# A change to a kernel

A Trainium2 kernel in Tile. Each change is traced through the code before it is run; then its result is given, and at the end why.

## The reference

~~~python
import jax, jax.numpy as jnp
from jax import lax
import numpy as np
D_MODEL = 1024
BATCH = 1
SEQ = 1024
DEPTH = 1
GRID_W = 64
D_MIX = D_MODEL
D_CONV = D_MIX // 2
D_ATTN = D_MIX - D_CONV
HEAD_DIM = 64
N_HEADS = D_ATTN // HEAD_DIM
CONV_WIDTH = 31
NA_ROWS = 8
NA_COLS = 16
D_FF = -(-8 * D_MODEL // (3 * 256)) * 256
D_IN = 2 * D_CONV + 3 * D_ATTN
EPS = 1e-6
kernel_name = "hybrid_conformer_conv_neighbourhood_attn_block"
def rms_norm(x, g):
    xf = x.astype(jnp.float32)
    y = xf * lax.rsqrt(jnp.mean(xf * xf, axis=-1, keepdims=True) + EPS)
    return (y * g.astype(jnp.float32)).astype(x.dtype)
def layer_norm(x, g, b):
    xf = x.astype(jnp.float32)
    mu = jnp.mean(xf, axis=-1, keepdims=True)
    xc = xf - mu
    y = xc * lax.rsqrt(jnp.mean(xc * xc, axis=-1, keepdims=True) + EPS)
    return (y * g.astype(jnp.float32) + b.astype(jnp.float32)).astype(x.dtype)
def conformer_conv(a, gate, dw_kernel, dw_bias, ln_g, ln_b):
    u = a * jax.nn.sigmoid(gate)
    pad = CONV_WIDTH // 2
    y = lax.conv_general_dilated(
        u, dw_kernel[:, None, :], window_strides=(1,), padding=[(pad, pad)],
        dimension_numbers=("NWC", "WIO", "NWC"), feature_group_count=u.shape[-1])
    y = y + dw_bias
    y = layer_norm(y, ln_g, ln_b)
    return jax.nn.silu(y)
def neighbourhood_attention(q, k, v, rpb):
    B, S, H, Dh = q.shape
    rows = S // GRID_W
    kh = min(NA_ROWS, rows)
    kw = NA_COLS
    qg = q.reshape(B, rows, GRID_W, H, Dh)
    kg = k.reshape(B, rows, GRID_W, H, Dh)
    vg = v.reshape(B, rows, GRID_W, H, Dh)
    cols = jnp.arange(GRID_W)
    col_start = jnp.clip(cols - kw // 2, 0, GRID_W - kw)
    col_idx = col_start[:, None] + jnp.arange(kw)[None, :]
    col_bias_idx = col_idx - cols[:, None] + (NA_COLS - 1)
    scale = Dh ** -0.5
    def row_block(r):
        row_start = jnp.clip(r - kh // 2, 0, rows - kh)
        q_r = lax.dynamic_index_in_dim(qg, r, axis=1, keepdims=False)
        k_rows = lax.dynamic_slice_in_dim(kg, row_start, kh, axis=1)
        v_rows = lax.dynamic_slice_in_dim(vg, row_start, kh, axis=1)
        k_win = k_rows[:, :, col_idx]
        v_win = v_rows[:, :, col_idx]
        s = jnp.einsum("bqhd,brqchd->bhqrc", q_r, k_win,
                       preferred_element_type=jnp.float32) * scale
        row_bias_idx = row_start + jnp.arange(kh) - r + (NA_ROWS - 1)
        bias = rpb[:, row_bias_idx][:, :, col_bias_idx]
        s = s + jnp.transpose(bias, (0, 2, 1, 3))[None].astype(jnp.float32)
        p = jax.nn.softmax(s, axis=(-2, -1))
        return jnp.einsum("bhqrc,brqchd->bqhd", p.astype(v_win.dtype), v_win)
    out = lax.map(row_block, jnp.arange(rows))
    return jnp.moveaxis(out, 0, 1).reshape(B, S, H * Dh)
def setup_inputs(seed: int = 0) -> dict:
    key = jax.random.key(seed)
    ks = jax.random.split(key, 16)
    f32 = jnp.float32
    n = lambda k, shape, s: (jax.random.normal(k, shape, f32) * s).astype(f32)
    return {
        "x": n(ks[0], (BATCH, SEQ, D_MODEL), 1.0),
        "norm1_g": 1.0 + n(ks[1], (DEPTH, D_MODEL), 0.02),
        "w_in": n(ks[2], (DEPTH, D_MODEL, D_IN), D_MODEL ** -0.5),
        "q_norm_g": 1.0 + n(ks[3], (DEPTH, HEAD_DIM), 0.02),
        "k_norm_g": 1.0 + n(ks[4], (DEPTH, HEAD_DIM), 0.02),
        "rpb": n(ks[5], (DEPTH, N_HEADS, 2 * NA_ROWS - 1, 2 * NA_COLS - 1), 0.1),
        "dw_kernel": n(ks[6], (DEPTH, CONV_WIDTH, D_CONV), CONV_WIDTH ** -0.5),
        "dw_bias": n(ks[7], (DEPTH, D_CONV), 0.02),
        "conv_ln_g": 1.0 + n(ks[8], (DEPTH, D_CONV), 0.02),
        "conv_ln_b": n(ks[9], (DEPTH, D_CONV), 0.02),
        "w_out": n(ks[10], (DEPTH, D_MIX, D_MODEL), D_MIX ** -0.5),
        "norm2_g": 1.0 + n(ks[11], (DEPTH, D_MODEL), 0.02),
        "w_gate": n(ks[12], (DEPTH, D_MODEL, D_FF), D_MODEL ** -0.5),
        "w_up": n(ks[13], (DEPTH, D_MODEL, D_FF), D_MODEL ** -0.5),
        "w_down": n(ks[14], (DEPTH, D_FF, D_MODEL), D_FF ** -0.5),
    }
def reference(x, norm1_g, w_in, q_norm_g, k_norm_g, rpb, dw_kernel, dw_bias,
              conv_ln_g, conv_ln_b, w_out, norm2_g, w_gate, w_up, w_down):
    B, S, _ = x.shape
    splits = [D_CONV, 2 * D_CONV, 2 * D_CONV + D_ATTN, 2 * D_CONV + 2 * D_ATTN]
    for l in range(DEPTH):
        h = rms_norm(x, norm1_g[l])
        z = h @ w_in[l]
        a, gate, q, k, v = jnp.split(z, splits, axis=-1)
        conv_out = conformer_conv(a, gate, dw_kernel[l], dw_bias[l],
                                  conv_ln_g[l], conv_ln_b[l])
        q = rms_norm(q.reshape(B, S, N_HEADS, HEAD_DIM), q_norm_g[l])
        k = rms_norm(k.reshape(B, S, N_HEADS, HEAD_DIM), k_norm_g[l])
        v = v.reshape(B, S, N_HEADS, HEAD_DIM)
        attn_out = neighbourhood_attention(q, k, v, rpb[l])
        mix = jnp.concatenate([conv_out, attn_out], axis=-1)
        x = x + mix @ w_out[l]
        h = rms_norm(x, norm2_g[l])
        x = x + (jax.nn.silu(h @ w_gate[l]) * (h @ w_up[l])) @ w_down[l]
    return x
_drawn_inputs = setup_inputs
def setup_inputs(seed=0):
    import zlib
    import numpy as np
    out = dict(_drawn_inputs(seed))
    spreads = {}
    factors = {'norm1_g': 5.151,
     'q_norm_g': 8.0,
     'k_norm_g': 8.0,
     'rpb': 5.783,
     'dw_bias': 11.391,
     'conv_ln_g': 19.796,
     'conv_ln_b': 19.197,
     'norm2_g': 4.093}
    for name, (base, spread) in spreads.items():
        noise = np.random.default_rng([zlib.crc32(name.encode()), seed]).standard_normal(out[name].shape)
        drawn = base * np.exp(spread * noise) if base else spread * noise
        out[name] = __import__('jax').numpy.asarray(drawn.astype(out[name].dtype))
    for name, factor in factors.items():
        out[name] = (out[name] * factor).astype(out[name].dtype)
    return out
~~~

## The kernel

This version passes the check below. Parts that the changes do not touch are left out, as marked.

~~~python
import numpy as np
import concourse.bass as bass
import concourse.tile as tile
from concourse import bacc, bass_utils, mybir
F32 = mybir.dt.float32
F32R = mybir.dt.float32r
AF = mybir.ActivationFunctionType
OP = mybir.AluOpType
PSUM = bass.MemoryType.PSUM
P = 128
D = 1024
S = 1024
KB = D // P
# ... lines 14 to 17 left out
FF = 2816
FB = FF // P
EPS = 1e-6
NEG = -1e30
GW = 64
AR = (11, 12)
SIDE = (16, 17, 18, 19, 20, 21, 22)
WIN = ((0, 23), (8, 31), (24, 31), (40, 24))
NCOL = (23, 31, 24)
def layout(v):
    f = {k: np.asarray(a)[0] for k, a in v.items()}
# ... lines 29 to 35 stand in the diff
        f["dw_kernel"].reshape(CW, 4, P).transpose(2, 1, 0).reshape(P, 4 * CW),
        f["dw_bias"].reshape(4, P).T,
        f["conv_ln_g"].reshape(4, P).T,
        f["conv_ln_b"].reshape(4, P).T,
        np.concatenate([f["q_norm_g"]] * 2)[:, None],
        np.concatenate([f["k_norm_g"]] * 2)[:, None],
        f["norm2_g"].reshape(KB, P).T,
    ], axis=1)
    xt = f["x"].T.reshape(4, 2, P, 2, 512).transpose(3, 0, 2, 1, 4)
    out = {
        "x": f["x"],
        "xp": f["x"].reshape(2, 8, 4, 16, D).transpose(4, 0, 2, 3, 1).reshape(KB, P, S),
        "xt": xt,
        "xa": np.concatenate([xt[0, 0, :, 0, :256], f["norm1_g"][:2 * P].reshape(2, P).T], axis=1),
# ... lines 50 to 56 stand in the diff
    }
    return {k: np.ascontiguousarray(a) for k, a in out.items()}
def body(tc, a):
    from contextlib import ExitStack
    with ExitStack() as ctx:
        build(ctx, tc, a)
def build(ctx, tc, a):
# ... lines 64 to 68 left out
    dr = ctx.enter_context(tc.tile_pool(name="dr", bufs=1, space=bass.MemoryType.DRAM))
    def T(tag, shape, bufs, name, dt=F32):
        return sb.tile(shape, dt, tag=tag, bufs=bufs, name=name)
    def G(name, dt=F32):
        return T("G", [P, 1024], 21, name, dt)
    def R(name):
        return T("R", [P, 1024], 4, name)
    def H(name, dt=F32):
        return T("H", [P, 4096], 7, name, dt)
# ... lines 78 to 84 stand in the diff
        return ps.tile([P, 512], F32, tag="tp", bufs=2, name=name)
    def cv(name):
        return ps.tile([P, 1024], F32, tag="cv", bufs=1, name=name)
    def split(hi, lo, src, sub=(pool,)):
        act.copy(hi, src)
        n = src.shape[-1] // len(sub)
        for i, eng in enumerate(sub):
            sl = slice(i * n, (i + 1) * n)
            eng.tensor_tensor(*[w[..., sl] for w in (lo, src, hi.bitcast(F32))], OP.subtract)
    def mac(acc, l, r, start, stop):
        (lh, ll), (rh, rl) = l, r
        pe.matmul(acc, lh, rh, start=start, stop=False, skip_group_check=True)
        pe.matmul(acc, lh, rl, start=False, stop=False, skip_group_check=True)
        pe.matmul(acc, ll, rh, start=False, stop=stop, skip_group_check=True)
    def lr(w):
        return w[:, :512], w[:, 512:]
    woven = []
    def weave():
        if woven:
            woven.pop(0)()
    def unravel():
        while woven:
# ... lines 107 to 109 left out
    def want(src, name, dst, sub=(pool,)):
        chunks.append((src, name, dst, sub))
    def issue():
        if pos[0] < len(chunks):
            src, name, _, _ = chunks[pos[0]]
            if pos[0] not in raws:
                raws[pos[0]] = R(name + "r")
            d = raws[pos[0]]
            if len(src.shape) == 3:
                d = d.rearrange("p (k m) -> p k m", k=src.shape[1])
            sl = slice(512 if name == "wk0" else 0, None)
            nc.sync.dma_start(d[:, sl], src[:, sl])
            pos[0] += 1
    def take(n=1, ahead=True):
        for _ in range(n):
            i = pos[1]
            while pos[0] <= i:
                issue()
            _, _, dst, sub = chunks[i]
            hi, lo = dst()
            split(hi, lo, raws.pop(i), sub)
# ... lines 131 to 133 left out
    def take_parts(jobs, n=4, sub=pool):
# ... lines 135 to 137 left out
        def part(o):
            sl = slice(o, o + w)
            split(hi[:, sl], lo[:, sl], raws[i][:, sl], (sub,))
            if o + w == 1024:
                raws.pop(i)
# ... lines 143 to 145 left out
    def g_pair(name, into):
        def dst():
            hl = (G(name + "h", F32R), G(name + "l", F32R))
# ... lines 149 to 174 left out
    def wo_dst(d, k0):
        def dst():
# ... lines 177 to 181 left out
            else:
                hl = (G(f"wo{d}{k0}h", F32R), G(f"wo{d}{k0}l", F32R))
# ... lines 184 to 194 left out
    def load_x(t):
        x_t[t] = G(f"x{t}")
        nc.sync.dma_start(x_t[t], a["x"][t * P:(t + 1) * P, :])
    def load_xt(h, kp, sl):
        if (h, kp) not in xr:
            xr[h, kp] = G(f"xt{h}{kp}").rearrange("p (k s) -> p k s", s=512)
        ks = slice(1, 2) if (h, kp, sl) == (0, 0, FIRST) else slice(0, 2)
        nc.sync.dma_start(xr[h, kp][:, ks, sl], a["xt"][h, kp][:, ks, sl])
    xr[0, 0] = G("xt00").rearrange("p (k s) -> p k s", s=512)
    raws[0] = R("wk0r")
    ones = ST("ones")[:, :P]
    ident = T("ident", [P, P], 1, "ident")
    par = T("par", [P, 154], 1, "par")
    one = T("one", [P, 1], 1, "one")
# ... lines 209 to 217 left out
    g1 = par[:, 0:8]
    dwk = par[:, 8:132].rearrange("p (c t) -> p c t", t=CW)
    dwb, lng, lnb = par[:, 132:136], par[:, 136:140], par[:, 140:144]
    qg, kg, g2 = par[:, 144:145], par[:, 145:146], par[:, 146:154]
    eps = T("eps", [P, 1], 1, "eps")
# ... lines 223 to 226 left out
    pool.memset(ones, 1.0)
    run_up = tp("up")
    for _ in range(9):
        pe.matmul(run_up[:, :P], ones, ones, start=True, stop=True)
    pool.affine_select(ident, ones, pattern=[[-1, P]], compare_op=OP.is_equal, fill=0.0,
                       base=0, channel_multiplier=1)
    qgs = T("qgs", [P, 1], 1, "qgs")
# ... lines 234 to 239 stand in the diff
        act.activation(sd, ss, AF.Sqrt, bias=eps, scale=scale)
        r = SM(name + "r", n)
        dve.reciprocal(r, sd)
        return r
    r1 = T("r1", [P, 8], 1, "r1")
    def h_split(h, k, sl):
        src, g = xr[h, k // 2][:, k % 2, sl], g1[:, k:k + 1]
        if (h, sl) == (0, FIRST) and k < 2:
            g = xa[:, 256 + k:257 + k]
            if k == 0:
                src = xa[:, :256]
        hi, lo = [w[:, k, sl] for w in hT[h]]
        act.activation(hi, src, AF.Copy, scale=g)
        dve.scalar_tensor_tensor(lo, src, g, hi.bitcast(F32), OP.mult, OP.subtract)
    def bn_sum(t, ss=None):
        st, mv = T("bn", [P, 2, 6], 2, f"sb{t}"), SM(f"sv{t}", 2)
        ss = SM(f"s1{t}", 1) if ss is None else ss
# ... lines 257 to 259 left out
        dve.scalar_tensor_tensor(ss, mv[:, 0:1], mv[:, 0:1], mv[:, 1:2], OP.mult, OP.add)
        return ss, 1.0
    def sq_sum(t, ss=None):
        ss = SM(f"s1{t}", 1) if ss is None else ss
# ... lines 264 to 267 left out
    def root1(t, ss, scale):
        n = ss.shape[-1]
        sd = SM(f"sd1{t}", n)
        act.activation(sd, ss, AF.Sqrt, bias=eps, scale=scale)
        dve.reciprocal(r1[:, t:t + n], sd)
    rb = []
    def r_rows(h):
        if not rb:
            rb.append(G("rb"))
# ... lines 277 to 280 left out
    def nat(n, t, bank=mm):
        z = bank(f"z{n}{t}")
        h, o = divmod(t * P, 512)
        for k in range(KB):
            mac(z, [q[:, k, o:o + P] for q in hT[h]],
                [q[:, (k % 2) * 512:(k % 2) * 512 + 512] for q in wn[n][k // 2]], k == 0, k == KB - 1)
# ... lines 287 to 293 left out
    def channel_sum(c):
        if c == 1:
            cs.append(G("cs"))
        if c > 0:
            pool.tensor_tensor(cs[0], u[0][0] if c == 1 else cs[0], u[c][0], OP.add)
    def sum_split(h):
        if h == 0:
            cr.extend([G("crh", F32R), G("crl", F32R), ST("onesr", F32R)[:, :P]])
            dve.tensor_scalar(cr[2], ident, 0.0, 1.0, op0=OP.mult, op1=OP.add)
        split(*[w[:, h * 512:(h + 1) * 512] for w in cr[:2] + cs])
    def conv_taps():
        for c in range(4):
            while len(u) <= c or not u[c][1]:
# ... lines 307 to 309 left out
            dve.tensor_scalar(acc, uc, dwk[:, c, 15:16], dwb[:, c:c + 1], op0=OP.mult, op1=OP.add)
            yield True
            for t in range(CW):
                if t != 15 and t not in SIDE:
                    o, i = span(t)
                    dve.scalar_tensor_tensor(acc[:, o], uc[:, i], dwk[:, c, t:t + 1], acc[:, o], OP.mult, OP.add)
                    yield True
            for _ in range(2 * len(SIDE)):
                if len(aside) <= c or not aside[c][1]:
                    side()
            dve.tensor_tensor(uc, acc, aside[c][0], OP.add)
# ... lines 321 to 323 left out
    def side_taps():
        for c in range(4):
            while len(u) <= c or not u[c][1]:
                yield
            uc = u[c][0]
            pa = G(f"pa{c}")
            aside.append([pa, False])
            for n, t in enumerate(SIDE):
                o, i = span(t)
                if n == 0:
                    pool.memset(pa[:, S - 1:], 0.0)
                    act.activation(pa[:, o], uc[:, i], AF.Copy, scale=dwk[:, c, t:t + 1])
                else:
                    pr = G(f"pr{c}{t}")
                    act.activation(pr[:, o], uc[:, i], AF.Copy, scale=dwk[:, c, t:t + 1])
                    pool.tensor_tensor(pa[:, o], pa[:, o], pr[:, o], OP.add)
# ... lines 340 to 345 left out
    def pump(n):
        for _ in range(n):
# ... lines 348 to 350 left out
    def head_sq(n, t, z):
        sq, ss = ST(f"sq{n}{t}"), SM(f"s{n}{t}")
        r = r1[:, t:t + 1]
        if n == 1 and t < 4:
            act.activation(sq, z, AF.Square, scale=r)
            dve.tensor_reduce(ss, sq.rearrange("p (h d) -> p h d", d=HD), mybir.AxisListType.X, OP.add)
        else:
            for h in range(NH):
                act.activation(sq[:, h * HD:(h + 1) * HD], z[:, h * HD:(h + 1) * HD], AF.Square, scale=r,
                               accum_out=ss[:, h:h + 1])
        sd = SM(f"d{n}{t}")
        act.activation(sd, ss, AF.Sqrt, bias=eps, scale=1.0 / HD)
        return sd
    def head_scale(n, t, z, sd):
# ... lines 365 to 367 left out
        dve.scalar_tensor_tensor(zn.rearrange("p (h d) -> p h d", d=HD), z.rearrange("p (h d) -> p h d", d=HD),
                                 r1[:, t:t + 1], r[:, :, None].to_broadcast([P, NH, HD]), OP.mult, OP.mult)
        return zn
    def head_T(n, t, zn):
# ... lines 372 to 374 left out
        if n == 0:
            q5 = qT.rearrange("p c (h b j i) -> p c h b j i", h=2, b=4, j=16)
            p5 = pt.rearrange("p (c i b j) -> p c i b j", c=4, i=2, j=16)
            for i in range(2):
                act.activation(q5[:, :, t // 4, :, :, 2 * (t % 4) + i], p5[:, :, i], AF.Copy, scale=qgs)
        else:
            act.activation(kT[:, :, t * P:(t + 1) * P], pt.rearrange("p (c s) -> p c s", s=P), AF.Copy, scale=kg)
    vd = dr.tile([S, 512], F32, name="vd")
    def value_out(t, z):
# ... lines 384 to 396 stand in the diff
            pump(n_taps)
        side()
    def head_post(n, t, z, lag=7):
        def f(n_taps):
            sd = head_sq(n, t, z)
            pump(2 + {(1, 5): 3, (0, 1): 2}.get((n, t), 0))
            zn = head_scale(n, t, z, sd)
# ... lines 404 to 407 left out
    def glu_step(c, h, part, accs, extra=None):
        acc = accs[part] = mm(f"gl{c}{h}{part}")
        w = [q.rearrange("p (k m) -> p k m", m=P) for q in wag[1 - part, c][0]]
        for k in range(KB):
            mac(acc, [q[:, k, :] for q in w], [q[:, k, :] for q in hT[h]], k == 0, k == KB - 1)
# ... lines 413 to 415 left out
        def gate(n_taps):
            sg = accs["sg"] = ST(f"sg{c}{h}")
            row = rb[0][:, h * 512:(h + 1) * 512]
            dve.tensor_tensor(sg, acc, row, OP.mult)
            act.activation(sg, sg, AF.Sigmoid)
            pump(2 if (c, h) == (1, 0) else 1)
            dve.tensor_tensor(sg, sg, row, OP.mult)
            pump(n_taps - 2)
        def val(n_taps):
            if h == 0:
                u.append([G(f"u{c}"), False])
            dve.tensor_tensor(u[c][0][:, h * 512:(h + 1) * 512], acc, accs["sg"], OP.mult)
# ... lines 428 to 431 left out
    zd = dr.tile([4, 2, 512], F32, name="zd")
    def bias_tables():
        neg = G("neg")
# ... lines 435 to 465 left out
    def behind(n=6):
        for _ in range(n):
            if aside_dma:
                aside_dma.pop(0)()
# ... lines 470 to 473 left out
    def four(kp, js, ts):
        for j, t in ((j, t) for j in js for t in ts):
            k = 2 * kp + j
            mac(zs[t], [q[:, k, t * P:(t + 1) * P] for q in hT[0]],
                [q[:, j * 512:(j + 1) * 512] for q in wn[1][kp]], k == 0, k == KB - 1)
# ... lines 479 to 506 left out
    dve.tensor_scalar(qgs, qg, HD ** -0.5, None, op0=OP.mult)
# ... lines 508 to 510 left out
    sq_sum(2, ss[:, 0:1])
    stats1(1)
    root1(2, ss, sq_sum(3, ss[:, 1:2])[1])
    for t in range(4):
        four(3, (0, 1), (t,))
        if t < 3:
            head_post(1, t, zs[t], 2)(4)
    for q in range(4):
# ... lines 519 to 524 stand in the diff
    for at_, k in zip((3, 4, 6, 7), range(4)):
        woven[at_] = lambda k=k: h_split(1, k, ALL)
    accs = {}
    glu_step(0, 0, 0, accs)
    for k in range(4, KB):
        h_split(1, k, ALL)
    ss = SM("s14", 4)
# ... lines 532 to 538 left out
    glu_step(0, 1, 1, accs, lambda _: r_rows(1))
# ... lines 540 to 556 left out
    def table(rh, ty):
        n = AR[rh] * NCOL[ty]
        src = tf[rh, ty].rearrange("j i h c -> (j i) (h c)")
        if rh == 0 and ty == 0:
            parts = [(G(f"tab{k}")[:, :4 * n], 4 * k) for k in range(2)]
# ... lines 562 to 564 left out
        for w, h0 in parts:
            nc.sync.dma_start(w, src[:, h0 * n:h0 * n + w.shape[-1]])
# ... lines 567 to 569 left out
    def value_rows(w, at_, g, src, n):
        m = n if n % 8 == 0 else 16
        for o in range(0, n, m):
            e = min(n, o + m)
            nc.sync.dma_start(w[at_ + o:at_ + e, g, :], src[o:e])
    def whole(n):
        return -(-n // 32) * 32
    def load_vw(cb, *gs):
        c0, ncol = WIN[cb]
        if (cb, gs[0] // 2) not in vwt:
            vwt[cb, gs[0] // 2] = G(f"vw{cb}{gs[0]}").rearrange("p (g d) -> p g d", d=512)
# ... lines 581 to 589 left out
    def load_first():
        c0, ncol = WIN[0]
        w = vwt["first"] = G("vwf").rearrange("p (g d) -> p g d", d=512)
# ... lines 593 to 603 left out
    at = []
# ... lines 605 to 610 left out
    def score_mm(i):
# ... lines 612 to 617 left out
        for hh in range(2):
            s = (mm(f"s{i}{hh}") if s2 is None else lr(s2)[hh])[:, :width(s_)]
# ... lines 620 to 623 left out
    def score_max(i, hh, s):
        s_, hp = divmod(i, 4)
        rh, cb = order[s_]
        if i not in es:
            et[i] = G(f"e{i}").rearrange("p (h n) -> p h n", h=2)
# ... lines 629 to 635 left out
        dve.tensor_tensor_reduce(out=es[i][:, hh], in0=s[hh], in1=tab[rh, cb][2 * hp + hh], scale=-1.0,
                                 scalar=3.0e38, op0=OP.add, op1=OP.min, accum_out=mx[i, hh])
    def score_exp(i, hh):
        e = es[i][:, hh]
        act.activation(e, e, AF.Exp, bias=mx.pop((i, hh)), scale=-1.0, accum_out=sums[i][:, hh:hh + 1])
# ... lines 641 to 644 left out
    def score_norm(i):
        rs = sums.pop(i)
        dve.reciprocal(rs, rs)
        for hh in range(2):
            pool.tensor_scalar(es[i][:, hh], es[i][:, hh], rs[:, hh:hh + 1], 1.0, op0=OP.mult, op1=OP.mult)
    def flip(i):
        if i % 2 == 0:
            cvs[i] = cv(f"p{i}")
        pp[i] = lr(cvs[i]) if i % 2 == 0 else [mm(f"p{i}{hh}") for hh in range(2)]
# ... lines 654 to 734 left out
    cm, xT, acc = [], {}, {}
# ... lines 736 to 754 left out
    def conv_dev(h):
# ... lines 756 to 764 left out
        dve.tensor_tensor(sq[0], sq[0], sq[2], OP.add)
        cw["s", h] = sq[0]
    def conv_var(h):
        if h == 0:
            cw["r", 0], pt = lr(cv("vr0"))
# ... lines 770 to 774 left out
        act.activation(sd, pt[:, :4], AF.Sqrt, bias=eps, scale=1.0 / 512)
# ... lines 776 to 781 left out
    def conv_norm(h, c):
        dve.tensor_tensor(of(c, h), of(c, h), cw["r", h], OP.mult)
    def conv_silu(h, c):
        w = of(c, h)
        act.activation(w, w, AF.Silu, bias=lnb[:, c:c + 1], scale=lng[:, c:c + 1])
        hi, lo = [q[:, c].rearrange("p (b j i) -> p b j i", b=4, j=16) for q in cm[h]]
        split(hi, lo, w.rearrange("p (i b j) -> p b j i", b=4, j=16), (dve,))
    def load_xT(m):
        xT[m] = G(f"xT{m}")
        nc.sync.dma_start(xT[m], a["xp"][m])
    def resid(m, h):
        w = xT[m][:, h * 512:(h + 1) * 512]
        dve.tensor_tensor(w, acc[m, h], w, OP.add)
# ... lines 795 to 801 left out
    for i in range(4, 32, 2):
# ... lines 803 to 833 left out
        if jobs:
            jobs.pop(0)()
# ... lines 836 to 858 left out
    slots = {0: lambda: (weigh(31), evac_hi(7), evac_lo(7)), 2: lambda: (conv_mean(1), conv_dev(1)),
             6: lambda: conv_var(0), 9: lambda: (conv_rows(0), [conv_norm(0, c) for c in range(4)]),
             11: lambda: conv_var(1), 15: lambda: (conv_rows(1), act.activation(warm, eps, AF.Silu)),
             16: lambda: (conv_silu(0, 0), conv_norm(1, 0))}
    woven.extend(slots.get(n, lambda: None) for n in range(17))
# ... lines 864 to 868 left out
    while pos[0] < min(len(chunks), pos[1] + 4):
        issue()
    for m in range(2, 4):
        acc[m, 0] = mm(f"pj{m}0")
        proj(m, 0, ATTN)
    cc = cv("pj01")
    acc[0, 1], acc[1, 1] = cc[:, :512], cc[:, 512:]
# ... lines 876 to 892 left out
        resid(m, 0)
    resid(3, 0)
    ssum, rn, rows = {}, {}, {}
    def square(m, h, eng=pool):
        sq = ST(f"sq2{m}{h}")
        act.activation(sq, xT[m][:, h * 512:(h + 1) * 512], AF.Square)
        if h not in ssum:
# ... lines 900 to 905 stand in the diff
            pe.matmul(pt[:, t:t + 1], ssum[h][:, t * P:(t + 1) * P], one, start=True, stop=True)
        sd, rn[h] = SM(f"r2{h}d", 4), SM(f"r2{h}r", 4)
        act.activation(sd, pt[:, :4], AF.Sqrt, bias=eps, scale=1.0 / D)
        dve.reciprocal(rn[h], sd)
    def token_rows(h):
        rows[h] = tp(f"rw{h}")
        for t in range(4):
# ... lines 913 to 946 stand in the diff
             "m2": {-1: ("P1", "P6"), 0: ("P2", "P5", "P7"), 2: ("P3", "P4")}}
    FIRST_I = {"m1": 4, "m2": 6}
    parted = lambda i, p: i >= FIRST_I.get(p, FB)
    products += [(i, p) for i in range(2, FB) for p in ORDER if not parted(i, p) and (i > 3 or p not in ("m1", "m2"))]
    starts = {i: products.index((i, "m6")) for i in range(2, FB, 2)}
    parts_at = {}
    for i, n0 in starts.items():
        for m, at_ in PARTS.items():
            for o, g in at_.items() if parted(i, m) else ():
                parts_at.setdefault(n0 + o, []).append((m, i, g))
    LEAD = {"load": 2, "P1": -2, "P6": -2, "P7": -2, "P4": -1}
    EARLY = [(i, p) for i0, ps_ in ((0, ("m1", "m2", "m7", "m4", "m6", "m5")), (2, ("m1", "m2")), (0, ("m3",))) for p in ps_
             for i in (i0, i0 + 1)]
    tasks = [(EARLY.index(ip) if ip in EARLY else n, ip) for n, ip in enumerate(products)]
    for n, gs in parts_at.items():
# ... lines 962 to 974 stand in the diff
        if p == "P1":
            quad[j, 0] = lr(G(f"qa{i}{m}", F32R))
            split(*quad[j, 0], w[:, :512], (pool,))
        elif p == "P6":
            sum4[j] = G(f"qs{i}{m}")
            s1, s2, s3, s4 = [sum4[j][:, o:o + 256] for o in range(0, 1024, 256)]
            for o, l, r, op in ((s1, w21, w22, OP.add), (s2, s1, w11, OP.subtract),
                                (s3, w11, w21, OP.subtract), (s4, w12, s2, OP.subtract)):
                dve.tensor_tensor(o, l, r, op)
            quad[j, 1] = lr(G(f"qb{i}{m}", F32R))
            split(*quad[j, 1], sum4[j][:, :512], (pool,))
        elif p == "P7":
            quad[j, 2] = lr(G(f"qc{i}{m}", F32R))
            split(*quad[j, 2], sum4[j][:, 512:], (pool,))
        else:
            t = ST(f"qd{i}{m}", F32R)
            quad[j, 3] = t[:, :256], t[:, 256:]
            split(*quad[j, 3], w22, (pool,))
    tok_raw, tok4, tmp4, pair_sl = {}, {}, {}, [None]
    TOK_AT = {1: (0, 0), 2: (1, 1), 3: (0, 1), 4: (1, 0)}
    def quarter_of(m, q):
        k, c = divmod(q, 2)
        k = 2 * k + HK * (m == "m2")
        return [w[:, k:k + 2, c * 256:c * 256 + 256] for w in h2]
    def tok_sum(m, n):
        g, c = TOK_AT[n]
        if (m, g) not in tok_raw:
            tok_raw[m, g] = G(f"qt{m}{g}").rearrange("p (c k s) -> p c k s", c=2, s=256)
        for k in range(2):
            x11, x12, x21, x22 = [xT[2 * q + k + HK * (m == "m2")][:, e:e + 256] for q in range(2) for e in (0, 256)]
            s1, s2 = [tok_raw[m, TOK_AT[w][0]][:, TOK_AT[w][1], k] if (m, TOK_AT[w][0]) in tok_raw else None for w in (1, 2)]
            l, r = {1: (x12, x11), 3: (x22, x12), 2: (x22, s1), 4: (x21, s2)}[n]
            dve.tensor_tensor(tok_raw[m, g][:, c, k], l, r, OP.subtract)
    def tok_split(m, n):
# ... lines 1009 to 1011 left out
        else:
            t = G(f"qT{n}{m}", F32R).rearrange("p (w k s) -> p w k s", w=2, s=256)
            tok4[m, n] = [t[:, 0], t[:, 1]]
        split(*tok4[m, n], tok_raw[m, g][:, c], (pool,))
    TOK = {17: [(tok_split, "m1", 2)], 18: [(tok_split, "m1", 1)], 19: [(tok_split, "m1", 3)], 21: [(tok_split, "m1", 4)],
           31: [(tok_split, "m2", 3)], 33: [(tok_split, "m2", 1)], 34: [(tok_split, "m2", 2)], 37: [(tok_split, "m2", 4)]}
    def part(m, i, p):
# ... lines 1019 to 1022 left out
        w = {"P1": 0, "P2": 0, "P6": 1, "P5": 1, "P3": 1}.get(p, 2)
        if p in ("P1", "P6", "P7"):
            banks[w] = (tp if w == 2 else mm)(f"q{i}{w}{m}")
        acc = banks[w][:, :256]
        q, h = {"P1": (0, 0), "P2": (0, 1), "P5": (1, 0), "P6": (1, 1), "P7": (2, 0), "P3": (2, 1), "P4": (3, 0)}[p]
        l = [w[:, h * 256:h * 256 + 256] for w in quad[j, q]]
        n = {"P5": 1, "P6": 2, "P7": 3, "P4": 4}.get(p)
# ... lines 1030 to 1034 left out
        if p == "P2":
            if m == "m1":
                gt[i], gt[i + 1] = G(f"g{i}"), G(f"g{i + 1}")
            else:
                sl[i], sl[i + 1] = lr(cv(f"sl{i}"))
        to = gt if m == "m1" else sl
# ... lines 1041 to 1043 left out
        r = gt[i + 1][:, 768:] if m == "m2" else o
        if p in ("P1", "P2"):
            act.copy(o, acc)
        else:
            dve.tensor_tensor(r if p == "P5" else o, acc, {"P4": u, "P7": r}.get(p, c1), OP.add)
        if m == "m2" and p in ("P3", "P4"):
            b = i + (p == "P4")
            dve.tensor_tensor(sl[b], sl[b], gt[b][:, :512], OP.add)
            act.activation(sl[b], sl[b], AF.Silu)
    def prep(n=1, upto=None):
        while tasks and (n > 0 if upto is None else tasks[0][0] <= upto):
            n -= 1
            job = tasks.pop(0)[1]
            if len(job) == 3:
# ... lines 1058 to 1078 stand in the diff
        return xT[k % HK + HK * (r[1] == "2")][:, 512 * (r[0] == "2"):512 * (r[0] == "2") + 512]
    def left(n, k, what):
        sub = pool if (n, k) in ON_POOL else dve
# ... lines 1082 to 1091 stand in the diff
            split(hi, lo, block(o, k), (sub,))
        if "cast" in what:
            act.copy(hi, block(o, k))
        if what == "sub":
            sub.tensor_tensor(lo, block(o, k), hi.bitcast(F32), OP.subtract)
    def lefts(n, first=None, upto=HK):
        for k in range(HK + 1):
            if k < HK:
                first(k) if first else left(n, k, "sum")
            if 0 < k <= upto:
                left(n, k - 1, "split")
# ... lines 1103 to 1116 stand in the diff
        part_ = CONV if (m, h) in acc else ATTN + CONV
        for n in range(KB):
            woven.append(lambda fs=beside.get((m, n), ()) if h else (): [f() for f in fs])
        if (m, h) not in acc:
# ... lines 1121 to 1126 stand in the diff
            resid(q, h)
            square(q, h, pool if m < 7 else dve)
        if h == 1 and m in (1, 2, 3, 4, 5, 6):
            prep(2)
    sop["A11"], sop["A12"] = ([[w[:, o + k] for k in range(HK)] for w in h2] for o in (0, HK))
    sd = dr.tile([QF, P, 7 * 512], F32, name="sd")
    LEFT = {"m1": "A11", "m2": "A12", "m3": "S4", "m4": "A22", "m5": "S1", "m6": "S2", "m7": "S3"}
    gt, bank, sl, u2, late = {}, {}, {}, {}, []
    def product(i, p):
        w = {"m1": "A", "m2": "A", "m7": "D", "m4": "D"}.get(p, "B")
        alone = p == "m2" and parted(i, "m1")
        first = p in ("m1", "m6", "m7") or alone
        if alone:
            if i % 2 == 0:
                pair_sl[0] = lr(cv(f"A{i}"))
            bank[i, w] = pair_sl[0][i % 2]
        elif first:
            bank[i, w] = (tp if w == "D" and i > 1 else mm)(f"{w}{i}")
        acc, (th, tl), s = bank[i, w], top.pop((i, p)), sop[LEFT[p]]
        for k in range(HK):
            mac(acc, [q[:, k * P:(k + 1) * P] for q in (th, tl)], [s[h][k] for h in range(2)],
                k == 0 and first, k == HK - 1)
            weave()
# ... lines 1150 to 1156 stand in the diff
    def evac(i, p, acc):
        if p == "m1":
            gt[i] = G(f"g{i}")
        l, r = lr(gt[i])
        if p == "m1":
# ... lines 1162 to 1168 stand in the diff
            sl[i] = ST(f"sl{i}") if i < 4 else acc
            if parted(i, "m1"):
# ... lines 1171 to 1181 stand in the diff
            gate2(i, acc)
            late.append(lambda: up2(i, r, acc))
    kept = {}
    def keep(i, j, w):
        k, h = divmod(i, 2)
        kept[h, j] = w
        if (j, h) != (1, 0):
            c = {(0, 0): 4, (0, 1): 5, (1, 1): 6}[j, h]
            nc.sync.dma_start(sd[k][:, c * 512:(c + 1) * 512], w)
        seen.add((i, j))
        if all((2 * k + hh, jj) in seen for hh in range(2) for jj in range(2)):
            g11, g21, g12, g22 = kept[0, 0], kept[0, 1], kept[1, 0], kept[1, 1]
            q = [G(f"sd{k}{n}") for n in range(2)]
            (s1, s2), (s3, s4) = lr(q[0]), lr(q[1])
            def f(n):
                o, x, y, op = ((s1, g21, g22, OP.add), (s2, s1, g11, OP.subtract),
                               (s3, g11, g21, OP.subtract), (s4, g12, s2, OP.subtract))[n]
# ... lines 1199 to 1203 left out
    SEQ = ("m1", "m2", "m6", "m5", "m7", "m3", "m4")
    COL = {"m1": 4, "m2": 5, "m6": 1, "m5": 0, "m7": 2, "m3": 3, "m4": 6}
    items = [(p, k) for p in SEQ for k in range(QF)]
    wd, sraw, blk, t2, ops, om = {}, {}, {}, {}, {}, {}
    def load_wd(k, h):
        if k not in wd:
            if k < 18:
                wd[k] = G(f"wd{k}")
# ... lines 1212 to 1216 left out
    def load_item(n):
# ... lines 1218 to 1220 left out
        if n % 2 == 0:
            sraw[n // 2] = R(f"sr{n}")
        w = lr(sraw[n // 2])[n % 2]
        nc.sync.dma_start(w, sd[k][:, COL[p] * 512:(COL[p] + 1) * 512])
        if p == "m1":
            load_wd(k, 0)
        if p == "m2":
            load_wd(k + QF, 0)
            load_wd(k, 1)
        if p == "m6":
            load_wd(k + QF, 1)
    def t2_at(k):
        if 0 not in t2:
            t2[0] = H("t2")
        return (t2[0] if k < 8 else om["m1"])[:, k % 8 * 512:k % 8 * 512 + 512]
    def prep_item(n):
# ... lines 1237 to 1243 left out
        w1, w2 = wd[k], wd.get(k + QF)
        if p == "m2":
            dve.tensor_tensor(w1[:, :512], w1[:, 512:], w1[:, :512], OP.subtract)
        if p == "m6":
            dve.tensor_tensor(t2_at(k), w2[:, 512:], w1[:, :512], OP.subtract)
        if p == "m7":
            dve.tensor_tensor(w1[:, 512:], w2[:, 512:], w1[:, 512:], OP.subtract)
        if p == "m4":
            dve.tensor_tensor(w2[:, :512], w2[:, :512], t2_at(k), OP.subtract)
        src = {"m1": lambda: w1[:, :512], "m2": lambda: w2[:, :512], "m3": lambda: w2[:, 512:],
               "m4": lambda: w2[:, :512], "m5": lambda: w1[:, :512], "m7": lambda: w1[:, 512:],
               "m6": lambda: t2_at(k)}[p]()
        split(q[:, 0], q[:, 1], lr(sraw[n // 2])[n % 2], (dve,))
        split(q[:, 2], q[:, 3], src, (dve,))
        ops[n] = q
    n_prep = [0]
    def prep_items(n):
        for _ in range(n):
            prep_item(n_prep[0])
            n_prep[0] += 1
    after = {1: lambda: (act.activation(warm, eps, AF.Silu), [norm2(k, 1) for k in range(HK)], lefts("S3", upto=2)),
             3: lambda: [left("S3", k, "split") for k in (2, 3)],
             4: lambda: lefts("A22", first=lambda k: norm2(k + HK, 1)),
             5: lambda: lefts("S2"),
             6: lambda: [left("S1", k, "sum cast") for k in range(HK)],
             7: lambda: left("S1", 0, "sub"),
             8: lambda: [left("S1", k, "sub") for k in (1, 2)],
             9: lambda: (left("S1", 3, "sub"), prep(), [tok_sum("m1", w) for w in (1, 2)]),
             10: lambda: (prep(), [left("S4", k, "sum cast") for k in range(HK)]),
             11: lambda: [left("S4", k, "sub") for k in (0, 1)],
             12: lambda: ([left("S4", k, "sub") for k in (2, 3)], prep(), tok_sum("m1", 3)),
             15: lambda: tok_sum("m1", 4),
             18: lambda: [tok_sum("m2", w) for w in (1, 3)],
             19: lambda: [tok_sum("m2", w) for w in (2, 4)]}
    prep(4)
    for n, (i, p) in enumerate(products):
# ... lines 1280 to 1285 left out
        if late and p != "m4":
            late.pop(0)()
        due = extra and p in ("m2", "m5", "m7", "m6", "m3")[:5 if parted(i, "m2") else 4]
        if due and not parted(i, "m1"):
            extra.pop(0)()
        for m, i0, g in parts_at.get(n, ()):
            for q in g:
                part(m, i0, q)
        if n > 11:
# ... lines 1295 to 1300 stand in the diff
            for q in range(4):
                load_item(q)
        if i == FB - 1 and p in ("m5", "m4", "m3"):
            prep_items(1 + (p == "m5"))
    while late:
        late.pop(0)()
    while extra:
        extra.pop(0)()
    GA = [mm(f"A{t}d") for t in range(4)]
    GB = [tp("B0d"), tp("B1d"), *lr(cv("B2d"))]
    res = {}
    def load_res(p, t):
        tok, d = {"m2": (0, 0), "m3": (0, 1), "m4": (1, 0), "m7": (1, 1)}[p]
        res[p, t] = ST(f"res{p}{t}")
        nc.sync.dma_start(res[p, t], xd[4 * d + t][:, tok * 512:(tok + 1) * 512])
    def store(p, t, w, queue=None, o=0):
        tok, d = {"m2": (0, 0), "m3": (0, 1), "m4": (1, 0), "m7": (1, 1)}[p]
        o += tok * 512
        (queue or (nc.scalar if p == "m4" else nc.sync)).dma_start(a["out"][4 * d + t][:, o:o + w.shape[-1]], w)
    def quarter(w, o, t):
        return w[:, o + t * 512:o + t * 512 + 512]
    def finish(p, t):
        acc = (GA if p in ("m1", "m2", "m7", "m4") else GB)[t]
        if p == "m1":
            if t == 0:
                om["m1"] = H("om1")
            (dve.tensor_copy, act.copy)[t % 2](quarter(om["m1"], 2048, t), acc)
        elif p == "m2":
            dve.tensor_tensor(res[p, t], acc, res[p, t], OP.add)
            store(p, t, res[p, t])
        elif p == "m6":
            if t == 0:
                om["u"] = H("ou")
            dve.tensor_tensor(quarter(om["u"], 0, t), acc, quarter(om["m1"], 2048, t), OP.add)
        elif p == "m5":
            dve.tensor_tensor(quarter(om["u"], 2048, t), acc, quarter(om["m1"], 2048, t), OP.add)
        else:
            w = {"m7": quarter(om["u"], 2048, t), "m3": quarter(om["m1"], 2048, t), "m4": quarter(om["u"], 0, t)}[p]
            dve.tensor_tensor(w, acc, w, OP.add)
            if (p, t) != (SEQ[-1], 3):
                store(p, t, w)
    def add_res(p, t):
        w = {"m7": quarter(om["u"], 2048, t), "m3": quarter(om["m1"], 2048, t), "m4": quarter(om["u"], 0, t)}[p]
        pool.tensor_tensor(w, w, res[p, t], OP.add)
    def down(n, t):
        p, k = items[n]
        acc, q = (GA if p in ("m1", "m2", "m7", "m4") else GB)[t], ops[n]
        mac(acc, [q[:, 2 + h, t * P:(t + 1) * P] for h in range(2)], [q[:, h] for h in range(2)],
            k == 0 and p in ("m1", "m6", "m7"), k == QF - 1)
    for s, p in enumerate(SEQ):
        for k in range(QF - 2):
            n = s * QF + k
# ... lines 1353 to 1355 left out
            if p == "m2" and k < 4:
                load_res(p, k)
            for q, at_, k0 in (("m7", "m7", 0), ("m4", "m7", 4), ("m3", "m3", 0)):
# ... lines 1359 to 1362 left out
        for ts in ((0,), (1,), (2,)) if p == SEQ[-1] else ((0,), (1,), (2, 3)):
            for t in ts:
                for k in (QF - 2, QF - 1):
                    down(s * QF + k, t)
            for t in ts:
                finish(p, t)
            if 1 in ts or 3 in ts:
                prep_items(1)
            if p == "m7" and 0 in ts:
                add_res("m4", 3)
            if p == SEQ[-1] and 1 in ts:
                finish(p, 3)
    for half in range(2):
        acc, part_ = GB[half][:, :256], slice(half * 256, half * 256 + 256)
        for k in (QF - 2, QF - 1):
            q = ops[(len(SEQ) - 1) * QF + k]
            mac(acc, [q[:, 2 + h, 3 * P:] for h in range(2)], [q[:, h, part_] for h in range(2)], k == QF - 2, k == QF - 1)
        w = quarter(om["u"], 0, 3)[:, part_]
        dve.tensor_tensor(w, acc, w, OP.add)
# ... lines 1382 to 1388 stand in the diff
        aps[k] = nc.dram_tensor(f"in_{k}", v.shape, mybir.dt.from_np(v.dtype), kind="ExternalInput").ap()
    aps["out"] = nc.dram_tensor("out_0_dram", (KB, P, S), F32, kind="ExternalOutput").ap()
    with tile.TileContext(nc) as tc:
        body(tc, aps)
    r = bass_utils.run_bass_kernel_spmd(nc, [ins], core_ids=[0])
    out = r.results[0]["out_0_dram"].reshape(D, 2, 4, 16, 8)
    return np.ascontiguousarray(out.transpose(1, 4, 2, 3, 0)).reshape(1, S, D)
~~~

## The check

Each version is built for the chip and then run in the instruction-level simulator with its race detector on. The run must end, and the outputs must be finite and agree with the reference within bounds. A version can fail by a data race, a semaphore race, a deadlock, NaN or inf, wrong values, a read of memory that it has not written, or a refusal by the build. The simulator fills memory that was never written with NaN and refuses most reads of bytes that still belong to an earlier tile. Tile gives a tile its slot at its first write; tiles of one tag take their slots in the order in which the code first writes them, while other ready work may be reordered; a deadlock over slots is found when the kernel is built.

## Change 1, to the kernel above

~~~diff
--- before.py
+++ after.py
@@ -29,7 +29,8 @@
     w_in = f["w_in"]
     ag = w_in[:, :2 * DC].reshape(KB, P, 8, P).transpose(2, 1, 0, 3)
     qkv = w_in[:, 2 * DC:].reshape(4, 2, P, 3, 512).transpose(3, 0, 2, 1, 4)
-    gu = np.stack([f["w_gate"], f["w_up"]]).reshape(2, KB, P, FB, P).transpose(3, 0, 2, 1, 4)
+    gu = np.stack([f["w_gate"], f["w_up"]]).reshape(2, 2, KB // 2, P, FB, P).transpose(4, 1, 0, 3, 2, 5)
+    gu = gu.reshape(FB, 4, P, 512)[:, [0, 1, 3, 2]]
     wd = f["w_down"].reshape(FB, P, D)
     par = np.concatenate([
         f["norm1_g"].reshape(KB, P).T,
@@ -50,7 +51,7 @@
         "ag": ag.reshape(8, P, KB * P),
         "qkv": qkv.reshape(3, 4, P, 1024),
         "wo": f["w_out"],
-        "gu": gu.reshape(FB, 2, P, KB * P),
+        "gu": gu.reshape(FB, P, 2048),
         "wd": wd,
         "rpb": f["rpb"],
         "par": par,
@@ -78,7 +79,7 @@
     def ST(name, dt=F32):
         return T("st", [P, 512], 5, name, dt)
     def SM(name, n=8):
-        return T("sm", [P, 8], 12, name)[:, :n]
+        return T("sm", [P, 8], 11, name)[:, :n]
     def mm(name):
         return ps.tile([P, 512], F32, tag="mm", bufs=4, name=name)
     def tp(name):
@@ -234,6 +235,25 @@
     t1 = [dr.tile([NH, 16, 15, ncol], F32, name=f"t1{ty}") for ty, ncol in enumerate(NCOL)]
     tf = {(rh, ty): dr.tile([16, 8, NH, AR[rh] * NCOL[ty]], F32, name=f"tf{rh}{ty}")
           for rh in range(2) for ty in range(3)}
+    QF = FB // 2
+    ms = [m + h * QF for m in range(QF) for h in range(2)]
+    QUAD = {"b11": 0, "b12": 1, "b22": 2, "b21": 3, "T1": 0, "T3": 1, "T2": 2, "T4": 3}
+    td = [dr.tile([P, 2048], F32, name=f"td{i}") for i in range(FB)]
+    def quadrant(i, q):
+        w = td[i] if q[0] == "T" else a["gu"][ms[i]]
+        return w[QUAD[q] * 32:QUAD[q] * 32 + 32]
+    def copy_in(i):
+        if i < FB:
+            nc.sync.dma_start(td[i], a["gu"][ms[i]])
+    adds = [(i, *q) for i0 in range(0, FB, 2) for q in (("T1", "b12"), ("T3", "b22"), ("T2", "T1"), ("T4", "T2"))
+            for i in (i0, i0 + 1)]
+    def add_in(n=1):
+        for _ in range(n):
+            if adds:
+                i, o, w = adds.pop(0)
+                if o == "T4":
+                    copy_in(i + 4)
+                nc.gpsimd.dma_start(quadrant(i, o), quadrant(i, w), accum_op=OP.add, max_dma_last_dim=8192)
     def rstd_of(ss, scale, name):
         n = ss.shape[-1]
         sd = SM(name + "d", n)
@@ -384,13 +404,17 @@
         vs = ST(f"vs{t}")
         act.activation(vs, z, AF.Copy, scale=r1[:, t:t + 1])
         nc.scalar.dma_start(vd[t * P:(t + 1) * P, :], vs)
-    pend = []
+    pend, n_step = [], [0]
+    ADD_AT = (3, 9, 21)
     def step(post=None, n_taps=4):
         todo = pend[:]
         pend.clear()
         if post is not None:
             pend.append(post)
         behind()
+        n_step[0] += 1
+        if ADD_AT[0] <= n_step[0] and not (ADD_AT[1] <= n_step[0] < ADD_AT[2] and n_step[0] % 2):
+            add_in()
         for f in todo:
             f(n_taps)
         if not todo:
@@ -519,6 +543,8 @@
         load_xt(1, q, ALL)
     for t in range(4, 8):
         load_x(t)
+    for i in range(4):
+        copy_in(i)
     take(1)
     r_rows(0)
     head_post(1, 3, zs[3], 2)(4)
@@ -900,6 +926,8 @@
             ssum[h] = sq
         else:
             eng.tensor_tensor(ssum[h], ssum[h], sq, OP.add)
+    ng2 = g1[:, :4]
+    dve.tensor_scalar(ng2, g2[:, 4:], -1.0, None, op0=OP.mult)
     def token_sums(h):
         pt = tp(f"ss{h}")
         for t in range(4):
@@ -913,34 +941,30 @@
             pe.transpose(rows[h][:, t * P:(t + 1) * P], rn[h][:, t:t + 1].to_broadcast([P, P]), ident)
     def norm2(k, h):
         w = xT[k][:, h * 512:(h + 1) * 512]
-        dve.scalar_tensor_tensor(w, w, g2[:, k:k + 1], rows[h], OP.mult, OP.mult)
-    HK, QF = KB // 2, FB // 2
-    raw_gu, top, tsum = {}, {}, {}
-    def load_gu(i, j):
-        if i < FB:
-            raw_gu[i, j] = R(f"gu{i}{j}")
-            nc.sync.dma_start(raw_gu[i, j], a["gu"][ms[i], j])
+        g = ng2[:, k - 4:k - 3] if h and k > 3 else g2[:, k:k + 1]
+        dve.scalar_tensor_tensor(w, w, g, rows[h], OP.mult, OP.mult)
+    HK = KB // 2
+    top, raw_gu, n_split, n_load = {}, {}, [0], [0]
+    FACTOR = {"m1": "b11", "m2": "b21", "m3": "b22", "m4": "T4", "m5": "T1", "m6": "T2", "m7": "T3"}
+    def load_gu():
+        if n_load[0] < len(halves):
+            w = R(f"gu{n_load[0]}")
+            for h in range(2):
+                i, p = ip = halves[n_load[0]]
+                while any((i, FACTOR[p]) == w[:2] for w in adds):
+                    add_in()
+                raw_gu[ip] = lr(w)[h]
+                nc.sync.dma_start(raw_gu[ip], quadrant(i, FACTOR[p]).rearrange("r (a m) -> (r a) m", a=4))
+                n_load[0] += 1
     tqs = {}
     def tq_slot(name, q, dt=F32):
         if name not in tqs:
             tqs[name] = H(name, dt)
         return tqs[name][:, q * 1024:(q + 1) * 1024]
-    ON_POOL = {("S3", 2), ("S3", 3), ("A22", 1), ("S4", 3), (3, 2), (3, 4),
+    ON_POOL = {("S3", 2), ("S3", 3), ("A22", 1), ("S4", 3),
                (0, "m4"), (0, "m5"), (1, "m4"), (1, "m6")}
     ON_DVE = {(3, "m3"), (3, "m7")}
-    def t_sums(i, ns):
-        (b11, b21), (b12, b22) = lr(raw_gu[i, 0]), lr(raw_gu[i, 1])
-        for n in ns:
-            if n in (1, 3):
-                if i > 1:
-                    tsum[i, n // 2] = G(f"ts{i}{n}")
-                else:
-                    tsum[i, n // 2] = tq_slot("tqa", 2 * i + n // 2)
-            o = lr(tsum[i, (n - 1) // 2])[(n - 1) % 2]
-            l, r = ((b12, b11), (b22, lr(tsum[i, 0])[0]), (b22, b12), (b21, lr(tsum[i, 0])[1]))[n - 1]
-            (pool if (i, n) in ON_POOL else dve).tensor_tensor(o, l, r, OP.subtract)
     ORDER = ("m1", "m6", "m7", "m2", "m5", "m4", "m3")
-    ms = [m + h * QF for m in range(QF) for h in range(2)]
     products = [(i, p) for i0 in (0, 2) for p in ("m1", "m2") for i in (i0, i0 + 1)]
     products += [(i, p) for p in ("m7", "m4", "m6", "m5", "m3") for i in range(2)]
     PARTS = {"m1": {-7: ("P1", "P6"), -5: ("P2", "P5", "P7"), -3: ("P3", "P4")},
@@ -962,13 +986,15 @@
         for m, i, g in gs:
             tasks += [(n - LEAD[q] - 0.5, (m, i, q)) for q in (("load",) if "P1" in g else ()) + g if q in LEAD]
     tasks.sort(key=lambda w: w[0])
+    halves = [job for _, job in tasks if len(job) == 2]
     quad, raw4, sum4 = {}, {}, {}
     def prep_part(m, i, p):
-        j, o = (m, i), 512 * (m == "m2")
+        j = (m, i)
         if p == "load":
             raw4[j] = G(f"qr{i}{m}")
             for b in range(2):
-                nc.sync.dma_start(raw4[j][:, b * 512:(b + 1) * 512], a["gu"][ms[i + b], 0][:, o:o + 512])
+                src = quadrant(i + b, "b11" if m == "m1" else "b21").rearrange("r (a m) -> (r a) m", a=4)
+                nc.sync.dma_start(raw4[j][:, b * 512:(b + 1) * 512], src)
             return
         w = raw4[j]
         w11, w12, w21, w22 = [w[:, o:o + 256] for o in range(0, 1024, 256)]
@@ -1058,21 +1084,15 @@
                 prep_part(*job)
                 continue
             i, p = job
-            if i > 1 and p in ("m6", "m7"):
-                t_sums(i, (1, 2) if p == "m6" else (3, 4))
-            b = {"m1": (0, 0), "m2": (0, 1), "m3": (1, 1)}.get(p)
-            m = {"m5": 0, "m6": 1, "m7": 2, "m4": 3}.get(p)
-            src = lr(raw_gu[i, b[0]])[b[1]] if b else lr(tsum[i, m // 2])[m % 2]
             if i < 4 and p in ("m1", "m2"):
                 top[i, p] = lr(tq_slot(("tqb", "tqc")[i // 2], i % 2 + 2 * (p == "m2"), F32R))
             else:
                 top[i, p] = lr(G(f"t{i}{p}", F32R))
             on_dve = (i < 2 and (i, p) not in ON_POOL) or (i, p) in ON_DVE
-            split(*top[i, p], src, (dve,) if on_dve else (pool,))
-            if p == ("m7" if i in (2, 3) or parted(i, "m2") else "m2"):
-                load_gu(i + 2, 0)
-            if p == "m3":
-                load_gu(i + 2, 1)
+            split(*top[i, p], raw_gu.pop((i, p)), (dve,) if on_dve else (pool,))
+            n_split[0] += 1
+            if n_split[0] % 2 == 0:
+                load_gu()
     sop = {}
     h2 = [H(f"h2{w}", F32R).rearrange("p (k s) -> p k s", s=512) for w in range(2)]
     def block(r, k):
@@ -1082,10 +1102,12 @@
         if n not in sop:
             q = H(n, F32R).rearrange("p (w k s) -> p w k s", w=2, s=512)
             sop[n] = [[q[:, h, i] for i in range(HK)] for h in range(2)]
-        o, l, r, op = {"S3": ("21", "11", "21", OP.subtract), "A22": ("22", "22", "22", None),
-                       "S2": ("22", "22", "21", OP.subtract), "S1": ("21", "22", "11", OP.add),
+        o, l, r, op = {"S3": ("21", "21", "11", OP.subtract), "A22": ("22", "22", "22", None),
+                       "S2": ("22", "22", "21", OP.subtract), "S1": ("21", "11", "22", OP.subtract),
                        "S4": ("22", "12", "22", OP.subtract)}[n]
-        if op is not None and "sum" in what:
+        if n == "S2" and "sum" in what:
+            dve.scalar_tensor_tensor(block(o, k), block(l, k), -1.0, block(r, k), OP.mult, OP.subtract)
+        elif op is not None and "sum" in what:
             dve.tensor_tensor(block(o, k), block(l, k), block(r, k), op)
         hi, lo = sop[n][0][k], sop[n][1][k]
         if "split" in what:
@@ -1103,14 +1125,13 @@
     def h2_one(k):
         norm2(k, 0)
         split(h2[0][:, k], h2[1][:, k], xT[k][:, :512])
-    for i, j in ((0, 0), (0, 1), (1, 0), (1, 1)):
-        load_gu(i, j)
+    for _ in range(4):
+        load_gu()
     units = [(m, 0) for m in range(4, KB)] + [(m, 1) for m in range(KB)]
     for m in range(4):
         square(m, 0)
     beside = {(1, 1): [lambda: token_sums(0)], (1, 3): [lambda: token_rows(0)],
-              (0, 1): [lambda: t_sums(0, (1, 2))], (0, 3): [lambda: t_sums(0, (3, 4))],
-              (2, 1): [lambda: t_sums(1, (1, 2))], (3, 1): [lambda: t_sums(1, (3, 4))]}
+              }
     for kb, at_ in enumerate(((2, 0), (2, 3), (2, 6), (3, 1), (3, 4), (3, 7), (4, 3), (4, 7))):
         beside.setdefault(at_, []).append(lambda kb=kb: h2_one(kb))
     for m, h in units:
@@ -1121,6 +1142,7 @@
             acc[m, h] = mm(f"pj{m}{h}")
         proj(m, h, part_)
         unravel()
+        add_in()
         if (m, h) == (0, 1):
             continue
         for q in (0, 1) if (m, h) == (1, 1) else (m,):
@@ -1150,7 +1172,7 @@
         return acc
     def gate2(i, acc):
         dve.tensor_tensor(acc, acc, u2[i], OP.add)
-        act.activation(acc, acc, AF.Silu)
+        act.activation(acc, acc, AF.Silu, scale=-1.0)
     def up2(i, r, acc):
         dve.tensor_tensor(r, acc, r, OP.mult)
         keep(i, 1, r)
@@ -1162,7 +1184,7 @@
             act.copy(l, acc)
         elif p == "m6":
             u2[i] = ST(f"u2{i}")
-            dve.tensor_tensor(u2[i], acc, l, OP.add)
+            dve.tensor_tensor(u2[i], acc, l, OP.subtract)
             if i < 2:
                 gate2(i, bank[i, "D"])
         elif p == "m2":
@@ -1171,11 +1193,11 @@
                 dve.tensor_tensor(acc, acc, l, OP.add)
             act.activation(sl[i], acc, AF.Silu)
         elif p in ("m5", "m7"):
-            dve.tensor_tensor(r, acc, l if p == "m7" else r, OP.add)
+            dve.tensor_tensor(r, acc, l if p == "m7" else r, OP.subtract if p == "m7" else OP.add)
             if i < 2 and p == "m5":
                 up2(i, r, bank[i, "D"])
         elif p == "m3":
-            dve.tensor_tensor(l, acc, l, OP.add)
+            dve.tensor_tensor(l, acc, l, OP.subtract)
             dve.tensor_tensor(l, sl[i], l, OP.mult)
             keep(i, 0, l)
         elif i > 1:
@@ -1295,6 +1317,8 @@
             prep(upto=n + (4 if n > 14 else 6))
         if due and parted(i, "m1"):
             extra.pop(0)()
+        if n > 15 and n % 2 == 0:
+            add_in()
         for f, *w in TOK.get(n, ()):
             f(*w)
         if i == FB - 1 and p == "m7":
@@ -1382,7 +1406,7 @@
         store(SEQ[-1], 3, w, (nc.scalar, nc.sync)[half], half * 256)
 def kernel(**inputs):
     arrays = layout(inputs)
-    nc = bacc.Bacc("TRN2", target_bir_lowering=False, num_devices=1, dynamic_dma_scratch_size=64)
+    nc = bacc.Bacc("TRN2", target_bir_lowering=False, num_devices=1, dynamic_dma_scratch_size=128)
     aps, ins = {}, {}
     for k, v in arrays.items():
         ins[f"in_{k}"] = v
~~~

### Trace

1. Hunks in order.
- `layout`: `gu` becomes `(FB, P, 2048)`, four quarters per block in the order `[0, 1, 3, 2]`.
- `SM`: tag "sm" goes from 12 slots to 11.
- New DRAM tiles `td[0..21]`, with `quadrant`, `copy_in`, `adds` and `add_in` (GpSimd DMA, `accum_op=OP.add`).
- `step` calls `add_in()` by `ADD_AT`; `copy_in(0..3)` is issued after `load_x`.
- `ng2 = g1[:, :4]` is written in `par`; `norm2` uses it for `h and k > 3`.
- `load_gu` loads two halves per "R" tile; `t_sums` is removed; `halves` is added.
- `prep_part`, `prep` and `left` get new sources and signs; `add_in()` is added to two more loops.
- `gate2` and `evac` change signs; the scratch size goes from 64 to 128.

2. Layout. After the transpose the axes are (fb, khalf, matrix, p, k4, m). The quarter index is khalf*2+matrix: 0 gate top, 1 up top, 2 gate bottom, 3 up bottom. The order `[0,1,3,2]` gives b11, b12, b22, b21, matching `QUAD`. Each quarter is 128*512 = 65536 elements = 32 rows of 2048, so `w[QUAD*32:+32]` is exact. In `"r (a m) -> (r a) m"` with a=4, flat r*2048+a*512+m gives partition 4r+a, the original p. `prep_part` formerly read gate columns 0:512 or 512:1024, now b11 or b21, the same bytes.

3. Weight sums. `td[i]` starts as [b11, b12, b22, b21].
- T1' = b11+b12
- T3' = b12+b22
- T2' = b22+T1'
- T4' = b21+T2'

Within a pair the order is T1, T1, T3, T3, T2, T2, T4, T4. T2 reads T1 after it is summed. T3 reads `a["gu"]` for b22, not the overwritten td quarter. These are the old sums with b12 negated: old T1 = b12-b11, T2 = b22-T1, T3 = b22-b12.

4. Signs. Write the token blocks as A11, A12, A21, A22, with `block("21")` = tokens 512+, k<4. `norm2(k+HK, 1)` now stores -A22.
- S3' = A21-A11, stored in "21".
- `sop["A22"]` = -A22.
- S2' = A22-S3' = A22-A21+A11. The old code gave A22-(A11-A21) = A22+A21-A11 =: S2old.

Are these meant to be equal? Recomputing: `(l * -1) - r` with l = -A22 and r = A21-A11 gives A22-A21+A11. That differs from S2old in the signs of A21 and A11.

5. Correction of step 4, by rechecking the old code. It had S3 = "11"-"21" = A11-A21 in "21", then S2 = "22"-"21" = A22-A11+A21, which is Winograd's S2 = S1-A11. So S2old stands as written. The new line is `scalar_tensor_tensor(block(o,k), block(l,k), -1.0, block(r,k), OP.mult, OP.subtract)` with l="22", r="21". It gives S2' = (-A22)(-1) - (A21-A11) = A11-A21+A22. The weights changed too, so the products have to be tested directly.

6. Remaining sums.
- S1' = "11"-"22" = A11-S2' = A21-A22.
- S4' = A12-S2' = A12-A11+A21-A22.

7. Products and evacuation, with l = M1 = A11 b11.
- `u2` = M6-M1 = S2'T2' - A11 b11.
- Bank D = M7+M4 = (A21-A11)(b12+b22) - A22(b11+b12+b21+b22).
- `gate2` forms D+u2. Coefficient of A11: -(b12+b22)+(b11+b12+b22)-b11 = 0. A21: (b12+b22)-(b11+b12+b22) = -b11. A22: -b21. The total is -(A21 b11+A22 b21), the negated gate of the second token half. `Silu, scale=-1.0` restores it.
- Bank B accumulates m6, m5, m3 (of these, `first` only for m6). M6+M5 = S2'(b11+b12+b22)+(A21-A22)(b11+b12), which is A11(b11+b12+b22) - A21 b22 + A22 b22.
- r after m7 = M7-M1 = A21(b12+b22) - A11(b11+b12+b22). With m5's `OP.add`, r = A21 b12 + A22 b22, the up projection of the second half.
- m3: M6+M5+M3-M1, with M3 = S4' b22. A11: b12+b22-b22 = b12. A21: 0. A22: 0. A12: b22. This is the up projection of the first half.
- m2: A accumulates M1+M2 = gate, unchanged.

The suspicion of step 4 closes: all four outputs are right. For i>1, `ORDER` puts m7 before m5. For i<2, the list (m7, m4, m6, m5, m3) does too. For parted m1, `l` must hold +M1; `part` reads only first-half tokens and b11/b21, with signs untouched.

8. `ng2` overwrites `g1[:, :4]`. The printed readers of `g1` are the `h_split` calls, all traced long before. `par` is one tile, so the tracked write-after-read orders the VectorE write. Columns 0:4 and 150:154 do not overlap. `ng2[:, k-4:k-3]` for k=4..7 is columns 0..3. `tok_sum` reads columns 0:512, unaffected by the negation. The `xd` residual store is left out; `square` reads `xT` before `norm2`, as traced.

9. Who writes `td[i]` before its first add? `copy_in(0..3)` is traced before the first printed `glu_step`. The `step` calls are left out; the first add needs `n_step >= 3`. The printed startup calls `head_post(...)(4)` directly, not through `step`. Adds 6 and 7 are T4 of i=0,1 and copy td4 and td5, whose first add is number 16. Pair (16,17) copies td20 and td21; pair (18,19) calls `copy_in(22)` and `copy_in(23)`, stopped by `i < FB`. All 22 tiles are filled.

10. Read before add? `load_gu` drains `adds` while `(i, FACTOR[p]) == w[:2]`. The generator's `w` is local to it, so the "R" tile `w` survives. Draining is in list order, so T2 follows T1. `halves` is defined before the first call. Its length is 22*7 = 154, less parted m1 (18), less parted m2 (16), = 120, which is even, so `range(2)` never overruns.

11. DMA order. The Trainium skill, "DMA: Bandwidth & Descriptors", states that two DMAs on one queue are unordered and that an accumulate needs a wait on the earlier DMA's semaphore. Here `td[i]` is a pool tile, so copy, add and load are tracked accesses with generated waits. Accumulate is issued from GpSimd as required, fp32 to fp32. In the T2 and T4 adds, source and destination rows are disjoint. Rows of 8192 bytes exceed the 2048 elements the page gives as the CCE limit only if counted wrongly: 2048 fp32 is exactly the limit. Whether scratch 128 holds the descriptors of a 32-row accumulate, the Trainium skill does not say.

12. "R" slots, 4 of them. Loads 0..3 fill halves 0..7. After splits 0 and 1, the fifth tile takes the first tile's slot, whose two readers are already traced. `halves` follows the sorted `tasks`, the order in which `prep` pops. `load_item` tiles come at i=21, m7, when the lookahead has split all halves. The first four loads wait for the last `wo` chunks, taken in omitted lines. "G" pressure falls with `tsum` gone.

13. "sm" at 11 slots and the doubled scratch. The peak count of live `SM` tiles depends on omitted lines, and the SBUF total cannot be formed. One slot of 32 bytes is given back against 64 added. A slot deadlock or a refusal for space is possible; the printed lines show neither.

14. Weighing. Layout, signs and counts close. No fault is certain. Possible ones, by order met: space or operand refusal at build, a slot cycle on "sm" or "R", a descriptor limit on the accumulating DMA. The riskiest new access is the load of a T quarter from `td[i]`, closed by `while any((i, FACTOR[p]) == w[:2] for w in adds): add_in()` on a tracked tile. The version is expected to pass.

Verdict before the run: it passes the check (chance of passing: 66 in 100).

### Result

The version passed the check. It also gave the right result on a Trainium2 chip.

## Why change 1 passed

A near version gave wrong values:

~~~text
output 0 (1, 1024, 1024): relative error 2.611e+00 (under 2e-2 is asked for); farthest at (0, 952, 495): -290.7308654785156 for 12.170954704284668
~~~

From that version to this one:

~~~diff
--- before.py
+++ after.py
@@ -254,5 +254,5 @@
                 if o == "T4":
                     copy_in(i + 4)
-                nc.gpsimd.dma_start(quadrant(i, o), quadrant(i, w), accum_op=OP.add)
+                nc.gpsimd.dma_start(quadrant(i, o), quadrant(i, w), accum_op=OP.add, max_dma_last_dim=8192)
     def rstd_of(ss, scale, name):
         n = ss.shape[-1]
@@ -952,4 +952,6 @@
             for h in range(2):
                 i, p = ip = halves[n_load[0]]
+                while any((i, FACTOR[p]) == w[:2] for w in adds):
+                    add_in()
                 raw_gu[ip] = lr(w)[h]
                 nc.sync.dma_start(raw_gu[ip], quadrant(i, FACTOR[p]).rearrange("r (a m) -> (r a) m", a=4))
@@ -1104,5 +1106,5 @@
                        "S2": ("22", "22", "21", OP.subtract), "S1": ("21", "11", "22", OP.subtract),
                        "S4": ("22", "12", "22", OP.subtract)}[n]
-        if n == "S2":
+        if n == "S2" and "sum" in what:
             dve.scalar_tensor_tensor(block(o, k), block(l, k), -1.0, block(r, k), OP.mult, OP.subtract)
         elif op is not None and "sum" in what:
~~~

The easiest place to break is the S2 sum in `left`. It works in place on `block("22", k)`, which holds -A22 from `norm2`, and it negates its first input. `lefts("S2")` calls `left` twice per k, with "sum" and then "split". The guard `if n == "S2" and "sum" in what:` lets it run once, giving A22-S3 with S3 = A21-A11.

The near version had `if n == "S2":`. The "split" call ran it again: -(A22-S3)-S3 = -A22. S2 lost its sum, and S1 and S4, formed from block "22", went wrong too, spoiling m6, m5 and m3. That is certain on every schedule and fits `relative error 2.611e+00` with finite values. The rule comes from the code; the older `left` had `"sum" in what` on its only summing branch.

The near version also lacked `while any((i, FACTOR[p]) == w[:2] for w in adds): add_in()`. Without it, a T quarter loaded before its add is traced holds the plain copy from `copy_in`: finite, ordered, wrong. Whether that happened depends on left-out `step` calls; the near version also lacked `max_dma_last_dim=8192` on the accumulating DMA, whose effect is not shown here. The three differences were not run apart, and the message names none of them.

The signs close in `gate2` by `scale=-1.0` and in `evac` by `OP.subtract` for m6, m7 and m3.

The trace in hindsight. Step 7 decided it with the sign algebra; step 10 closed the drain. No step named the guard `"sum" in what`; step 5 assumed one S2 sum per block.

Step 3 is false in "These are the old sums with b12 negated": that gives T2' and T3', but T1' only with the opposite sign, and the old T4 = b21-T2 becomes b21-T2', not T4' = b21+T2'. Step 7 used the new sums directly, so the verdict did not rest on it. Step 4 is right in both "A22-(A11-A21) = A22+A21-A11" and "S2' = A22-S3' = A22-A21+A11"; it raised their difference as a doubt, and steps 5 to 7 cleared it.

Step 13's "32 bytes is given back against 64 added" is right by count (8 fp32 values per slot; 64 to 128), though the unit of the scratch size is not printed and the total stayed unformed.

Steps 9, 12 and 13 rested on left-out lines, step 11 on no stated scratch rule. The result settles space, the "sm" and "R" slots, and the accumulating DMA, on the chip too.

To carry over. When a new branch with an in-place update goes into a helper called once per phase, check that it keeps the phase guard, and run the second call by hand. When sums move into queued DMAs, check that each load is traced after the add it needs.
